# A change to a kernel

A Trainium2 kernel in raw Bass. Each change is traced through the code before it is run; then its result is given, and at the end why.

## The inputs

From the reference program:

~~~python
D_MODEL = 1024
BATCH = 1
SEQ = 256
DEPTH = 1
PLE_DIM = 256
MIX_WIDTH = D_MODEL
HG_WIDTH = D_MODEL // 2
HG_HEADS = 4
HG_DK = HG_WIDTH // HG_HEADS
HG_DV = HG_WIDTH // HG_HEADS
HG_CHUNK = 64
SB_WIDTH = MIX_WIDTH - HG_WIDTH
SB_HEADS = 8
SB_DH = SB_WIDTH // SB_HEADS
SB_BLOCK = 128
D_FF = -(-8 * D_MODEL // (3 * 256)) * 256
IN_COLS = 4 * HG_WIDTH + 3 * SB_WIDTH
EPS = 1e-6
D_MIX = D_MODEL
D_LRU = D_MIX // 2
LRU_HEADS = 8
LRU_HEAD_DIM = D_LRU // LRU_HEADS
CONV_WIDTH = 4
LRU_C = 8.0
D_GLA = D_MIX - D_LRU
GLA_HEADS = 4
GLA_DV = D_GLA // GLA_HEADS
GLA_DK = GLA_DV // 2
GLA_GATE_RANK = 16
GLA_GATE_NORM = 16.0
GLA_CHUNK = 64
N_GROUPS = 4
EXPERTS_PER_GROUP = 8
N_EXPERTS = N_GROUPS * EXPERTS_PER_GROUP
TOP_K = 2
D_EXPERT = D_MODEL // 2
MOE_BLOCK = 256
D_IN_PROJ = 2 * D_LRU + 2 * GLA_HEADS * GLA_DK + 2 * D_GLA + GLA_GATE_RANK
_drawn_inputs = setup_inputs
def setup_inputs(seed=0):
    out = dict(first_inputs(seed))
    for name, value in second_inputs(seed + 1).items():
        if name != "x":
            out[name + "_2"] = value
    return out
def setup_inputs(seed=0):
    import zlib
    import numpy as np
    out = dict(_drawn_inputs(seed))
    spreads = {}
    factors = {'conv_b_2': 3.393,
     'lru_br_2': 23.312,
     'lru_bi_2': 7.56,
     'gla_ba_2': 8.0,
     'b_coarse_2': 28.581,
     'b_fine_2': 8.0}
    for name, (base, spread) in spreads.items():
        noise = np.random.default_rng([zlib.crc32(name.encode()), seed]).standard_normal(out[name].shape)
        drawn = base * np.exp(spread * noise) if base else spread * noise
        out[name] = __import__('jax').numpy.asarray(drawn.astype(out[name].dtype))
    for name, factor in factors.items():
        out[name] = (out[name] * factor).astype(out[name].dtype)
    return out
~~~

## The kernel

This version passes the check below. Parts that the changes do not touch are left out, as marked.

~~~python
from contextlib import ExitStack
import concourse.bass as bass
from concourse import mybir
F32 = mybir.dt.float32
F32R = mybir.dt.float32r
I32 = mybir.dt.int32
U32 = mybir.dt.uint32
ALU = mybir.AluOpType
ACT = mybir.ActivationFunctionType
AX = mybir.AxisListType
P = 128
EPS = 1e-6
# ... lines 13 to 15 left out
def build_program(nc, d, out):
    T, D = d["x"].shape[1:]
    KT = D // P
    TT = T // P
    D_FF = d["w_down"].shape[1]
    IN1 = d["w_in"].shape[2]
# ... lines 22 to 24 left out
    HT = HW // P
# ... lines 26 to 35 left out
    NE, _, DE = d["w_gate_2"].shape[1:]
# ... lines 37 to 40 left out
    WIN = 32
# ... lines 42 to 44 left out
    CH = 2048
    assert (T, D, DE, NE) == (256, 1024, 512, 32) and HW == 512
    ctx = ExitStack()
    with ctx:
# ... lines 49 to 59 stand in the diff
            sqs += sq_pairs
            outs += out_tiles
        for layers in ((("proj1", IN1 // 512), ("proj2", IN2 // 512)),
# ... lines 63 to 72 left out
        done = 0
        for layer, n in (("wout1", 6), ("ffn", KT), ("pgate", 4), ("proj2", KT), ("wout2", 4)):
# ... lines 75 to 83 stand in the diff
        shared["yp_lo"] = ("yp_lo", 1)
        levels = 8
        for engine, steps in (
# ... lines 87 to 94 left out
                           ("e21_ready", 1), ("xs_out", 8), ("fin_sc", 2))),
# ... lines 96 to 102 stand in the diff
                           ("a2_ready", 1), ("lru_m", 1), ("u_ready", 1), ("lru_h", 4),
# ... lines 104 to 107 left out
                           ("perm_set", 2), ("fin_copy", 1), ("fin_sq", 2), ("fin_bias", 1), ("fin_mul", 4))),
# ... lines 109 to 116 stand in the diff
                          ("crow_done", 1), ("lg_done", 1), ("rank_done", 1), ("xs_done", 8),
                          ("comb_done", 1)))):
            done = 0
# ... lines 120 to 123 left out
        def sem(name):
            name, _ = shared.get(name, (name, 0))
            if name not in sems:
                sems[name] = ctx.enter_context(nc.semaphore(name))
            return sems[name]
        def with_float32r(name, shape):
            at = -(-nc.sbuf_base // 32) * 32
            plain = sb(name, shape)
            return plain, nc.alloc_sbuf_tensor_at(name + "_r", shape, F32R, offset=at)
        Wlo, Wlo_r = with_float32r("Wlo", [P, 6 * CH])
        Whi, Whi_r = with_float32r("Whi", [P, 6 * CH])
        slot = [Wlo[:, i * CH:(i + 1) * CH] for i in range(6)]
# ... lines 136 to 142 stand in the diff
                                          offset=nc.sbuf_base - KT * T * 4)
        hT = sb("hT", [P, KT * T])
        mixin = sb("mixin", [P, KT * T])
        G4 = sb("G4", [P, HT * T])
        T4, T4_r = with_float32r("T4", [P, HT * T])
        V4 = sb("V4", [P, TT * HW])
        SV4 = sb("SV4", [P, TT * HW])
        S4 = sb("S4", [P, HT * T])
        SX2 = sb("SX2", [P, HT * P])
        rms = sb("rms", [P, HT * T])
        uT = R24[:, 0:KT * T]
        sq = R24[:, KT * T:2 * KT * T]
        xk = R24[:, 2 * KT * T:3 * KT * T]
        mixT = Whi[:, 5 * CH:6 * CH]
        zb = Whi[:, 0:3072]
        lb_ = Whi[:, 3072:6144]
        ident = sb("ident", [P, P])
# ... lines 160 to 175 left out
        small = sb("small", [P, 64])
# ... lines 177 to 181 left out
        VO, at = {}, 0
# ... lines 183 to 186 left out
        def v(name, k=0):
            return vec[:, VO[name] + k:VO[name] + k + 1]
        bank = [ctx.enter_context(nc.psum_tensor(f"bank{i}", [P, 512], F32)) for i in range(4)]
        acc = ctx.enter_context(nc.psum_tensor("acc", [P, 4, 512], F32))
        bank += [acc[:, i, :] for i in range(4)]
        def tile(region, k, n=1):
            return region[:, k * T:(k + n) * T]
        def half(region, k, t):
            return region[:, k * T + t * P:k * T + (t + 1) * P]
# ... lines 196 to 206 left out
        def upto(name, value=1):
            _, before = shared.get(name, (name, 0))
            return sem(name), value + before
        def signal_free(e, engine):
            for name in FREE[engine]:
# ... lines 212 to 218 stand in the diff
        PROJ2_ORDER = (0, 1, 4, 5, 6, 7, 2, 3, 8, 9)
        IN2_FULL = IN2 // 256 * 256
        HALF = CH // 2
        def sp_load(sp, layer, i, j):
            name, w, _, sl = layer[:4]
            sp.dma_start(slot[sl[j]].rearrange("p (k n) -> p k n", k=KT),
                         w.rearrange("(k p) n -> p k n", p=P)[:, :, bass.ds(i * 512 + j * 256, 256)]
                         ).then_inc(sem(f"{name}_full{j}"), 16)
# ... lines 227 to 246 left out
        def act_hi(act, layer, i, j):
            name, sl, parts = layer[0], layer[3], layer[4]
            act.wait_ge(*upto(f"{name}_full{j}", i * 16 + 16))
            for h in range(2):
                c = slice(h * HALF, (h + 1) * HALF)
                act.activation(slot_r[parts[2 * j]][:, c], slot[sl[j]][:, c], ACT.Copy
                               ).then_inc(sem(f"{name}_hi{j}"), 1)
        def dve_lo(dve, layer, i, j):
            name, sl, parts = layer[0], layer[3], layer[4]
            for h in range(2):
                c = slice(h * HALF, (h + 1) * HALF)
                dve.wait_ge(*upto(f"{name}_hi{j}", i * 2 + (h + 1)))
                dve.tensor_tensor(slot_r[parts[2 * j + 1]][:, c], slot[sl[j]][:, c],
                                  slot_r[parts[2 * j]][:, c].bitcast(F32), ALU.subtract
                                  ).then_inc(sem(f"{name}_lo{j}"), 1)
        def act_first(act, layer):
            for j in range(2):
                act_hi(act, layer, 0, j)
        def dve_first(dve, layer):
            for j in range(2):
                dve_lo(dve, layer, 0, j)
# ... lines 268 to 284 left out
        def act_source(act, name, src, at, ready):
            for b in range(4):
                ready(b)
                act.activation(tile(R24_r[:, at[0]:at[0] + KT * T], 2 * b, 2), tile(src, 2 * b, 2),
                               ACT.Copy).then_inc(sem(f"{name}_src_hi"), 1)
# ... lines 290 to 296 left out
        def pe_chunk(pe, b, parts, at, name, ready=None, between=None):
# ... lines 298 to 331 left out
        def rms_of(name):
            at = {"nsb": T, "npost": 2 * T, "nfpost": 2 * T}.get(name, 0)
            return rms[:, at:at + T]
        def act_square(act, name, b, src, dst):
            act.activation(tile(dst, 2 * b, 2), src, ACT.Square).then_inc(sem(f"{name}_sq"), 1)
# ... lines 337 to 355 left out
        NORM_BANK = {"npost": 6, "nffn": 7, "nfpost": 7, "nmix2": 7}
        BAND = T // 4
        def token_rms(name):
            at = 2 * T + BAND * tuple(NORM_BANK).index(name)
            return rms[:, at:at + BAND]
        def token_ss(name):
# ... lines 362 to 367 stand in the diff
            for k in range(KT):
                if k % 2 == 0:
                    pe.wait_ge(*upto(f"{name}_sq", k // 2 + 1))
                for g in range(4):
                    mm = pe.matmul(token_ss(name)[g * 32:(g + 1) * 32, :], ones[:, 0:32],
                                   tile(squares, k)[:, g * BAND:(g + 1) * BAND],
                                   start=(k == 0), stop=(k == KT - 1))
            mm.then_inc(sem(f"{name}_ss"), 1)
        def pe_token_row(pe, name):
            pe.wait_ge(*upto(f"{name}_rinv"))
            for g in range(4):
# ... lines 379 to 384 stand in the diff
        def dve_token_rinv(dve, name):
            dve.wait_ge(*upto(f"{name}_rms"))
            dve.reciprocal(token_rms(name), token_rms(name)).then_inc(sem(f"{name}_rinv"), 1)
        def dve_rinv(dve, name):
            dve.wait_ge(*upto(f"{name}_rms"))
            dve.reciprocal(rms_of(name), rms_of(name)).then_inc(sem(f"{name}_rinv"), 1)
        def dve_norm(dve, name, src, gain, dst, n):
            dve_rinv(dve, name)
            dve.wait_ge(*upto(f"{name}_rinv"))
            for k in range(n):
# ... lines 395 to 400 stand in the diff
        og_sq = projR[:, 0:HT * T]
        og_rms, og_scale = rms[:, 0:T], acc[:, :, 0:T]
        pick = ntri_ge
# ... lines 404 to 464 left out
        sil, hid = V4[2 * WIN:P, 0:256], V4[2 * WIN:P, 256:512]
# ... lines 466 to 512 left out
        NF = D_FF // 256
        ada_w = d["w_ada_2"][0].rearrange("(k p) n -> p k n", p=P)
        ADA_B = 6 * D // CH
# ... lines 516 to 520 left out
        ADA_REST = [(b, k) for k in range(KT) for b in range(1, ADA_B)]
# ... lines 522 to 532 left out
        def _(sp):
# ... lines 534 to 552 left out
            for j in range(2):
                sp.wait_ge(*upto(f"proj1_lo{j}", IN1 // 512 * 2))
# ... lines 555 to 559 left out
            def ada_rest(m):
                b, k = ADA_REST[m]
                if m >= 2:
                    sp.wait_ge(*upto("ada_mac", m - 1))
                sp.dma_start(ada_raw[m % 2], ada_w[:, k, b * CH:(b + 1) * CH]
# ... lines 565 to 576 stand in the diff
                if i:
                    sp.wait_ge(*upto("down_lo", i))
                sp.dma_start(slot[4].rearrange("p (k n) -> p k n", k=2),
                             ffn_d[:, bass.ds(i * 2, 2), :]).then_inc(sem("down_full"), 16)
# ... lines 581 to 590 left out
            for i in range(NF - 1):
                if 2 <= 2 * i < len(ADA_REST):
# ... lines 593 to 603 stand in the diff
                         ).then_inc(sem("pproj_full"), 16)
# ... lines 605 to 612 stand in the diff
                for r in range(2):
# ... lines 614 to 619 left out
            for c in range(4):
# ... lines 621 to 626 stand in the diff
                row = slot[9][j * 32:j * 32 + 1, (b - 1) * 512:b * 512]
# ... lines 628 to 850 left out
        def _(act):
# ... lines 852 to 926 left out
                    act.activation(lb_[:, part], zb[:, part], ACT.Abs).then_inc(sem("sp"), 1)
# ... lines 928 to 933 left out
                                       ).then_inc(sem("sp"), 1)
# ... lines 935 to 940 left out
                                       ).then_inc(sem("sp"), 1)
# ... lines 942 to 946 left out
            for li in range(len(ALL_LEVELS) - 1):
                L = ALL_LEVELS[li]
# ... lines 949 to 973 left out
            for b in range(2):
                act.wait_ge(*upto("ohg_done", b + 1))
# ... lines 976 to 980 left out
            for b in range(2):
                act.wait_ge(*upto("osb_done", b + 1))
                for m in range(2):
                    k = 2 * b + m
                    act.activation(tile(R24_r, HT + k), bank[2 + b][:, m * T:(m + 1) * T], ACT.Copy,
                                   scale=v("sb_out_norm", k)).then_inc(sem("wout1_src_hi"), 1)
            for b in range(2):
                act.wait_ge(*upto("wout1_src_lo", 4 + 2 * b))
# ... lines 989 to 998 stand in the diff
# ... lines 999 to 1007 left out
            for b in range(4):
                act.wait_ge(*upto("h1_ready", b + 1))
                for k in range(2 * b, 2 * b + 2):
                    act.activation(tile(R24_r[:, SRC_HI[0]:SRC_HI[0] + KT * T], k), tile(hT, k), ACT.Copy,
                                   scale=v("ffn_pre_norm", k)).then_inc(sem("ffn_src_hi"), 1)
# ... lines 1013 to 1050 stand in the diff
            pp_out(2)
            def gate_out(i, j):
                act.activation(tile(mixT, 4 * i + 2 * j, 2), bank[pgate[5][j]][:, :], ACT.Sigmoid
                               ).then_inc(sem(f"pgate_out{j}"), 1)
            for j in range(2):
# ... lines 1056 to 1058 left out
                if j == 0:
                    act.wait_ge(*upto("pp_done", 2))
# ... lines 1061 to 1067 left out
                act_square(act, "nmix2", b, tile(hT, 2 * b, 2), xk)
            act.wait_ge(*upto("pgate_done1", 2))
            gate_out(1, 1)
            def shift(name, mod_tile):
                for k in range(KT):
                    act.wait_ge(*upto(f"{name}_out", k + 1))
                    act.activation(tile(uT, k), tile(uT, k), ACT.Identity,
                                   bias=modT[:, mod_tile + k:mod_tile + k + 1]
# ... lines 1076 to 1078 left out
            act_square(act, "nmix2", 3, tile(hT, 6, 2), xk)
            act.wait_ge(*upto("nmix2_ss"))
            act_token_root(act, "nmix2", token_ss("nmix2"))
            for k in range(KT):
# ... lines 1083 to 1088 stand in the diff
            def proj2_out(c):
                i, j = divmod(c, 2)
                at, func = PROJ2_ORDER[c], ACT.Silu if PROJ2_ORDER[c] >= 8 else ACT.Copy
# ... lines 1092 to 1103 left out
            act.activation(glr[:, :], bank[4][0:GATE_RANK, 0:T], ACT.Copy).then_inc(sem("glr_out"), 1)
# ... lines 1105 to 1181 left out
                act_square(act, "nffn2", b, tile(hT, 2 * b, 2), xk)
# ... lines 1183 to 1215 left out
                    def gate(w):
                        act.wait_ge(*upto("gu_done", before + (1 if w is None else w + 1)))
                        act.activation(sil, gu_bank(w)[0:2 * WIN, 0:256], ACT.Silu
                                       ).then_inc(sem("sil"), 1)
# ... lines 1220 to 1256 left out
        def _(pe):
# ... lines 1258 to 1395 left out
                    mm.then_inc(sem("ohg_done"), 1)
# ... lines 1397 to 1406 left out
                    mm.then_inc(sem("osb_done"), 1)
            pe_norm(pe, "nhg", HT, xk, bank[7][:, 0:T])
            def wout1_chunk(i, j, first=False):
# ... lines 1410 to 1413 left out
                for part in range(2):
# ... lines 1415 to 1424 left out
                    if part == 0 and i == 1 and j == 1:
                        mm.then_inc(sem("mix_first"), 1)
# ... lines 1427 to 1439 left out
            pe_token_row(pe, "npost")
# ... lines 1441 to 1491 stand in the diff
                        mm = pe.matmul(bank[PP_BANKS[b]][:, m * T:(m + 1) * T],
                                       slot[5][:, k * D + (2 * b + m) * P:k * D + (2 * b + m + 1) * P],
                                       tile(pT, k), start=(k == 0), stop=(k == PLE // P - 1))
# ... lines 1495 to 1507 stand in the diff
                pe.wait_ge(*upto(f"pgate_lo{j}", i * 2 + 2))
# ... lines 1509 to 1513 left out
            pp(3).then_inc(sem("pp_done"), 1)
# ... lines 1515 to 1517 left out
            pe.wait_ge(*upto("ada_mac", len(ADA_REST)))
            for b in range(1, ADA_B):
                pe.wait_ge(*upto(f"pgate_out{b - 1}", 2))
                for j in range(4):
                    mm = pe.matmul(bank[ADA_BANK[b]][32 * j:32 * j + 32, :], ones[:, 0:32],
                                   ada_sum[b][:, j * 512:(j + 1) * 512], start=True, stop=True,
                                   skip_group_check=True)
# ... lines 1525 to 1755 left out
                        mm.then_inc(sem("gu_done"), 1)
# ... lines 1757 to 1774 left out
                        mm.then_inc(sem("yw_done"), 1)
# ... lines 1776 to 1790 left out
        def _(dve):
# ... lines 1792 to 1800 left out
                        op0=ALU.mult, op1=ALU.subtract).then_inc(sem("x_lo"), 1)
# ... lines 1802 to 1878 left out
            def grow(li):
                L = ALL_LEVELS[li]
# ... lines 1881 to 1899 left out
            def collect(n, b0, mask):
# ... lines 1901 to 1903 left out
                for b in range(2):
# ... lines 1905 to 1908 left out
                    else:
                        L = LEVELS[mask]
# ... lines 1911 to 1956 left out
            def per_token(ap):
                return ap.rearrange("p (n t) -> p n t", t=T)
            def rinv_of(name):
                return rms_of(name).unsqueeze(1).to_broadcast([P, 2, T])
# ... lines 1961 to 1970 left out
            for b in range(2):
                dve.wait_ge(*upto("wout1_src_hi", 4 + 2 * b))
                for m in range(2):
                    k = 2 * b + m
                    dve.scalar_tensor_tensor(
                        out=tile(R24_r[:, KT * T:2 * KT * T], HT + k), in0=bank[2 + b][:, m * T:(m + 1) * T],
                        scalar=v("sb_out_norm", k), in1=tile(R24_r, HT + k).bitcast(F32),
                        op0=ALU.mult, op1=ALU.subtract).then_inc(sem("wout1_src_lo"), 1)
            def lo(raw, hi, dst, name, count):
                dve.wait_ge(*upto(f"{name}_hi", count))
                dve.tensor_tensor(dst, raw, hi.bitcast(F32), ALU.subtract
                                  ).then_inc(sem(f"{name}_lo"), 1)
            def mix_out(c):
                i, j = divmod(c, 2)
                dve.wait_ge(*upto("mix_first") if c == 3 else upto(f"wout1_done{j}", i + 1))
# ... lines 1986 to 1996 left out
# ... lines 1997 to 2008 stand in the diff
            dve.wait_ge(*upto("npost_bc"))
            def staged(first, second):
# ... lines 2011 to 2017 left out
            def h1(b):
# ... lines 2019 to 2023 left out
                dve.tensor_tensor(tile(hT, 2 * b, 2), tile(hT, 2 * b, 2), tile(mixT, 2 * b, 2), ALU.add
                                  ).then_inc(sem("h1_ready"), 1)
            src_hi, src_lo = (R24_r[:, a:a + KT * T] for a in SRC_HI)
            def ffn_source(b):
                for k in range(2 * b, 2 * b + 2):
                    dve.wait_ge(*upto("ffn_src_hi", k + 1))
                    dve.scalar_tensor_tensor(out=tile(src_lo, k), in0=tile(hT, k),
# ... lines 2031 to 2049 stand in the diff
                dve.wait_ge(*upto(f"ada_raw{m % 2}", 16 * (m // 2 + 1)))
                if k == 0:
                    ins = dve.tensor_scalar(total, raw, c, None, ALU.mult)
                else:
                    dve.wait_ge(*upto("ada_mac", m - 1))
                    ins = dve.scalar_tensor_tensor(out=total, in0=raw, scalar=c, in1=total,
# ... lines 2056 to 2083 stand in the diff
                                         op0=ALU.add, op1=ALU.mult).then_inc(sem(ready), 1)
# ... lines 2085 to 2090 left out
            dve.tensor_tensor(lru[:, HT:2 * HT], lru[:, HT:2 * HT], lru[:, 0:HT], ALU.subtract
                              ).then_inc(sem("lam_v"), 1)
# ... lines 2093 to 2127 stand in the diff
                dve.tensor_tensor(tile(mixT, 2 * b, 2), tile(mixT, 2 * b, 2), tile(xk, 2 * b, 2),
# ... lines 2129 to 2491 left out
                                          ).then_inc(sem("hid"), 1)
# ... lines 2493 to 2581 left out
~~~

## The check

Each version is built for the chip and then run in the instruction-level simulator with its race detector on. The run must end, and the outputs must be finite and agree with the reference within bounds. A version can fail by a data race, a semaphore race, a deadlock, NaN or inf, wrong values, a read of memory that it has not written, or a refusal by the build. The simulator fills memory that was never written with NaN and refuses most reads of bytes that still belong to an earlier tile.

## Change 1, to the kernel above

~~~diff
--- before.py
+++ after.py
@@ -49,11 +49,13 @@
         def sb(name, shape, dt=F32):
             return ctx.enter_context(nc.sbuf_tensor(name, shape, dt))
         shared, sqs, outs = {}, 0, 0
-        for n, (norm, sq_pairs, out_tiles) in enumerate((
+        parts = {"ss": 0, "rms": 0, "rinv": 0}
+        for norm, sq_pairs, out_tiles in (
                 ("n1", 0, 0), ("nhg", 2, 0), ("nsb", 2, 0), ("npost", 4, KT), ("nffn", 4, 0),
-                ("nfpost", 4, KT), ("nmix2", 4, KT), ("nffn2", 4, KT))):
-            for part in ("ss", "rms", "rinv"):
-                shared[f"{norm}_{part}"] = (f"norm_{part}", n)
+                ("nfpost", 2, 2), ("nmix2", 4, KT), ("nffn2", 4, KT)):
+            for part in parts:
+                shared[f"{norm}_{part}"] = (f"norm_{part}", parts[part])
+                parts[part] += 1 if norm != "nfpost" else 0 if part == "ss" else TT
             if sq_pairs:
                 shared[f"{norm}_sq"] = ("norm_sq", sqs)
             shared[f"{norm}_out"] = ("norm_out", outs)
@@ -75,9 +77,9 @@
             for part in ("hi", "lo"):
                 shared[f"{layer}_src_{part}"] = (f"src_{part}", done)
             done += n
-        FREE = {"act": ["proj1_out0", "proj1_out1", "wout1_out0", "wout1_out1", "gate_scaled"],
+        FREE = {"act": ["proj1_out0", "proj1_out1", "wout1_out0", "wout1_out1"],
                 "dve": ["hid_ready"],
-                "pe": ["down_done", "gu_done", "yw_done"]}
+                "pe": ["down_done", "tr_done", "gu_done", "yw_done"]}
         for names in FREE.values():
             for name in names:
                 shared.setdefault(name, (name, 1))
@@ -96,7 +98,7 @@
                 ("dve_a", (("x_lo", 8), ("lbd_ready", 1), ("csil_ready", 1), ("crep_ready", 8), ("f_ready", 4),
                            ("q_ready", 1), ("k_ready", 4), ("hgate_ready", 4), ("z_out", 8),
                            ("sx_ready", 8), ("hg_mul", 2), ("mix_out", 4),
-                           ("h1_ready", 4), ("up_first", 1), ("r_sq", 1), ("ffn_row", 1), ("yss", 1), ("h2_ready", 4),
+                           ("h1_ready", 4), ("ffn_col", 1), ("q_col", 3), ("y_tok", 1), ("h2_ready", 8),
                            ("h3_ready", 4))),
                 ("dve_b", (("gs_ready", 1), ("lam_v", 3), ("conv0", 8), ("gs2_ready", 1), ("conv1", 8), ("ls_ready", 1),
                            ("b64_ready", 8), ("b256_ready", 2), ("la_ready", 4), ("gi_ready", 1),
@@ -109,8 +111,8 @@
                 ("pool_a", (("lv_zero", 1),)),
                 ("pe_a", (("gT_done", 1), ("xT_done", 4), ("vT_done", 1), ("pT_done", 1), ("vtok_done", 4), ("z_done", 8),
                           ("lv_done", levels + 1), ("sx_done", 8),
-                          ("ohg_done", 2), ("osb_done", 2), ("mix_first", 1), ("npost_bc", 1), ("nffn_bc", 1),
-                          ("pp_first", 1), ("y_done", 4), ("pp_second", 1), ("nfpost_bc", 1), ("pp_done", 2),
+                          ("ohg_done", 2), ("osb_done", 2), ("mix_first", 1), ("npost_bc", 1), ("nffn_col", 1),
+                          ("pp_first", 1), ("y_done", TT), ("pp_second", 1), ("yT_done", 4), ("pp_done", 2),
                           ("nmix2_bc", 1))),
                 ("pe_b", (("glr_done", 1), ("ga_done", 1), ("lgate_done", 2), ("gl_done", 6),
                           ("gv_done", 2), ("og_done", 2), ("og_ss", 1), ("og_rows", 1),
@@ -136,7 +138,8 @@
         slot += [Whi[:, i * CH:(i + 1) * CH] for i in range(6)]
         slot_r = [Wlo_r[:, i * CH:(i + 1) * CH] for i in range(6)]
         slot_r += [Whi_r[:, i * CH:(i + 1) * CH] for i in range(6)]
-        projR = sb("projR", [P, (IN1 // P) * T])
+        projR, projR_r = with_float32r("projR", [P, (IN1 // P) * T])
+        slot_r.append(projR_r[:, 0:CH])
         xs_low = projR
         R24, R24_r = with_float32r("R24", [P, 3 * KT * T])
         w3_gate = nc.alloc_sbuf_tensor_at("w3_gate", [P, 2 * KT * T], F32,
@@ -212,7 +215,7 @@
                 e.drain().then_inc(sem(name), 1)
         SRC_LO, SRC_HI = (0, KT * T), (KT * T, 2 * KT * T)
         proj1 = ("proj1", d["w_in"][0], IN1 // 256, (0, 1), (6, 7, 8, 9), (0, 1), SRC_LO)
-        wout1 = ("wout1", d["w_out"][0], D // 256, (2, 3), (4, 5, 9, 10), None, SRC_LO)
+        wout1 = ("wout1", d["w_out"][0], D // 256, (2, 3), (4, 5, 10, 12), None, SRC_LO)
         pgate = ("pgate", d["ple_gate"][0], D // 256, (2, 3), (6, 7, 8, 9), (2, 3), SRC_LO)
         proj2 = ("proj2", d["w_in_2"][0], IN2 // 256, (0, 1), (10, 4, 6, 7), (0, 1), SRC_HI)
         wout2 = ("wout2", d["w_out_2"][0], D // 256, (2, 3), (5, 8, 9, 11), (2, 3), SRC_LO)
@@ -362,6 +365,8 @@
             return bank[NORM_BANK[name]][:, T:T + BAND]
         def token_row(name):
             return acc[:, :, T + BAND:T + 2 * BAND]
+        def token_col(name):
+            return bank[NORM_BANK[name]][:, T + BAND:T + BAND + TT]
         def banded(ap):
             return ap.rearrange("p (g n) -> p g n", g=4)
         def pe_token_norm(pe, name, squares):
@@ -379,6 +384,14 @@
                 mm = pe.matmul(token_row(name)[:, g, :], pick[g * 32:(g + 1) * 32, :],
                                token_rms(name)[g * 32:(g + 1) * 32, :], start=True, stop=True)
             mm.then_inc(sem(f"{name}_bc"), 1)
+        def pe_token_col(pe, name):
+            pe.wait_ge(*upto(f"{name}_rinv"))
+            for g in range(4):
+                at = (g % 2) * BAND
+                mm = pe.matmul(token_col(name)[at:at + BAND, g // 2:g // 2 + 1],
+                               token_rms(name)[g * 32:(g + 1) * 32, :], pick[g * 32:(g + 1) * 32, 0:1],
+                               start=True, stop=True)
+            mm.then_inc(sem(f"{name}_col"), 1)
         def act_token_root(act, name, src):
             act.activation(token_rms(name), src, ACT.Sqrt, bias=epsc[:, :], scale=1.0 / D
                            ).then_inc(sem(f"{name}_rms"), 1)
@@ -395,6 +408,20 @@
                 dve.scalar_tensor_tensor(out=tile(dst, k), in0=tile(src, k), scalar=gain(k),
                                          in1=rms_of(name), op0=ALU.mult, op1=ALU.mult
                                          ).then_inc(sem(f"{name}_out"), 1)
+        r_col, q_col, y_ss, y_f = (small[:, 32 + i * TT:32 + (i + 1) * TT] for i in range(4))
+        GU_RAW = {"gate": slot[0], "up": slot[1]}
+        GU_HI, GU_LO = (Whi_r[:, a * CH:(a + 2) * CH] for a in (0, 2))
+        def gu_raw(name, h):
+            return GU_RAW[name][:, h * HALF:(h + 1) * HALF].rearrange("p (k n) -> p k n", n=256)
+        def gu_part(part, name, h):
+            at = ("gate", "up").index(name) * 256
+            return part[:, h * CH:(h + 1) * CH].rearrange("p (k n) -> p k n", n=512)[:, :, at:at + 256]
+        y_tok = mixT
+        YT_BANKS = (2, 3, 4, 5)
+        def y_banks(t, h=0, n=2):
+            return acc[:, 2 * t + h:2 * t + h + n, :]
+        def y_part(t, h=0, n=2):
+            return y_tok[:, t * D + h * 512:t * D + (h + n) * 512].rearrange("p (g n) -> p g n", g=n)
         XC = V4[:, :]
         A8 = mixin[:, HT * T:2 * HT * T]
         gel, th = mixin[:, 0:HT * T], projR[:, 0:HT * T]
@@ -565,12 +592,12 @@
                              ).then_inc(sem(f"ada_raw{m % 2}"), 16)
             def ffn_load_gate(i):
                 if i:
-                    sp.wait_ge(*upto("gate_lo", i))
+                    sp.wait_ge(*upto("gate_lo", 2 * i))
                 sp.dma_start(slot[0].rearrange("p (k n) -> p k n", k=KT),
                              ffn_g[:, :, bass.ds(i * 256, 256)]).then_inc(sem("gate_full"), 16)
             def ffn_load_up(i):
                 if i:
-                    sp.wait_ge(*upto("up_lo", i))
+                    sp.wait_ge(*upto("up_lo", 2 * i))
                 sp.dma_start(slot[1].rearrange("p (k n) -> p k n", k=KT),
                              ffn_g[:, :, bass.ds(i * 256 + D_FF, 256)]).then_inc(sem("up_full"), 16)
             def ffn_load_down(i):
@@ -593,11 +620,10 @@
                     ada_rest(2 * i)
                 if i + 2 < NF:
                     ffn_load_gate(i + 2)
+                    ffn_load_up(i + 2)
                 if 2 <= 2 * i < len(ADA_REST):
                     ada_rest(2 * i + 1)
                 ffn_load_down(i + 1)
-                if i + 2 < NF:
-                    ffn_load_up(i + 2)
             sp.wait_ge(*upto("ada_mac", len(ADA_REST)))
             sp.dma_start(slot[5].rearrange("p (k n) -> p k n", k=PLE // P),
                          d["ple_proj"][0].rearrange("(k p) n -> p k n", p=P)
@@ -605,8 +631,8 @@
             sp.wait_ge(*upto("wout1_lo0", 4))
             sp.wait_ge(*upto("wout1_lo1", 4))
             sp_dense(sp, pgate)
-            sp.wait_ge(*upto("gate_lo", NF))
-            sp.wait_ge(*upto("up_lo", NF))
+            sp.wait_ge(*upto("gate_lo", 2 * NF))
+            sp.wait_ge(*upto("up_lo", 2 * NF))
             sp.wait_ge(*upto("bd_zero", 2))
             for dst, w in ((wrb, "lru_wr_2"), (wib, "lru_wi_2")):
                 wv = d[w][0].rearrange("(n two) i j -> two i n j", two=2)
@@ -621,6 +647,7 @@
                 proj2_load(sp, c)
             sp.wait_ge(*upto("pgate_lo0", 4))
             sp.wait_ge(*upto("pgate_lo1", 4))
+            sp.wait_ge(*upto("pgate_done1", 2))
             sp_first(sp, wout2)
             sp.wait_ge(*upto("ada_row", ADA_B))
             for n, (b, j) in enumerate(((1, 2), (1, 3), (2, 0), (2, 1))):
@@ -989,10 +1016,13 @@
                 act_square(act, "nsb", b, bank[2 + b][:, :], xk[:, HT * T:])
             root_table(act)
             act_root(act, "nhg", bank[7][:, 0:T], HW)
-            act.wait_ge(*upto("gate_full", 16))
-            act.activation(slot_r[6], slot[0], ACT.Copy).then_inc(sem("gate_hi"), 1)
-            act.wait_ge(*upto("up_full", 16))
-            act.activation(slot_r[8], slot[1], ACT.Copy).then_inc(sem("up_hi"), 1)
+            def gate_up_hi(i, h):
+                for name in ("gate", "up"):
+                    act.wait_ge(*upto(f"{name}_full", i * 16 + 16))
+                    act.activation(gu_part(GU_HI, name, h), gu_raw(name, h), ACT.Copy
+                                   ).then_inc(sem(f"{name}_hi"), 1)
+            gate_up_hi(0, 0)
+            gate_up_hi(0, 1)
             for j in range(2):
                 act.wait_ge(*upto(f"wout1_done{j}", 1))
                 act_hi(act, wout1, 1, j)
@@ -1013,38 +1043,56 @@
                 act_square(act, "nffn", b, tile(hT, 2 * b, 2), uT)
             act.wait_ge(*upto("nffn_ss"))
             act_token_root(act, "nffn", token_ss("nffn"))
-            def ffn_parts(i, last):
-                act.wait_ge(*upto("gate_done", i + 1))
+            def ffn_parts(i, banks=(0, 1), between=None, last=False):
                 if not last:
-                    act.wait_ge(*upto("gate_full", i * 16 + 32))
-                    act.activation(slot_r[6], slot[0], ACT.Copy).then_inc(sem("gate_hi"), 1)
-                act.wait_ge(*upto("gate_scaled", i + 1))
-                act.activation(S4[:, 0:512], S4[:, 0:512], ACT.Silu).then_inc(sem("silu_ready"), 1)
-                act.wait_ge(*upto("down_full", i * 16 + 16))
-                act.wait_ge(*upto("down_done", i))
-                act.activation(slot_r[10], slot[4], ACT.Copy).then_inc(sem("down_hi"), 1)
-                act.wait_ge(*upto("hid_ready", i + 1))
-                act.activation(T4_r[:, 0:512], S4[:, 512:1024], ACT.Copy).then_inc(sem("hid_hi"), 1)
+                    act.wait_ge(*upto("gu_part", i * 2 + 1))
+                    gate_up_hi(i + 1, 0)
+                if between:
+                    between()
+                act.wait_ge(*upto("gu_part", i * 2 + 2))
+                act.wait_ge(*upto("hid_ready", i * 2))
+                for t in range(TT):
+                    act.activation(S4[:, t * 256:(t + 1) * 256], bank[banks[t]][:, 0:256], ACT.Silu,
+                                   scale=r_col[:, t:t + 1]).then_inc(sem("silu_ready"), 1)
                 if not last:
-                    act.wait_ge(*upto("up_full", i * 16 + 32))
-                    act.wait_ge(*upto("up_done", i + 1))
-                    act.activation(slot_r[8], slot[1], ACT.Copy).then_inc(sem("up_hi"), 1)
-            with act.Fori(0, NF - 1) as i:
-                ffn_parts(i, False)
-            ffn_parts(NF - 1, True)
-            act_first(act, pgate)
+                    gate_up_hi(i + 1, 1)
+                    act.wait_ge(*upto("down_full", i * 16 + 16))
+                    act.wait_ge(*upto("down_done", i))
+                    act.activation(slot_r[10], slot[4], ACT.Copy).then_inc(sem("down_hi"), 1)
+                else:
+                    act.wait_ge(*upto("down_full", i * 16 + 16))
+                    act.activation(slot_r[8], slot[4], ACT.Copy).then_inc(sem("down_hi"), 1)
+                    act_hi(act, pgate, 0, 0)
+                    act.wait_ge(*upto("down_done", i))
+                act.wait_ge(*upto("tr_done", i + 1))
+                act.activation(T4_r[:, 0:512], bank[2][:, :], ACT.Copy).then_inc(sem("hid_hi"), 1)
+            ffn_parts(0, (2, 3), lambda: act.wait_ge(*upto("ffn_col")))
+            with act.Fori(1, NF - 1) as i:
+                ffn_parts(i)
+            ffn_parts(NF - 1, last=True)
             root_table(act)
             def pp_out(b):
                 act.activation(tile(xk, 2 * b, 2), bank[PP_BANKS[b]][:, :], ACT.Copy
                                ).then_inc(sem("pp_out"), 1)
             act.wait_ge(*upto("pp_first"))
             pp_out(0)
-            for b in range(4):
-                act.wait_ge(*upto("y_done", b + 1))
-                act_square(act, "nfpost", b, bank[2 + b][:, :], uT)
-            act.wait_ge(*upto("yss"))
-            act_token_root(act, "nfpost", token_rms("nfpost"))
-            act_source(act, "pgate", hT, SRC_LO, lambda b: act.wait_ge(*upto("h2_ready", b + 1)))
+            def y_root(t):
+                act.wait_ge(*upto("y_done", t + 1))
+                act.activation(uT[:, t * D:(t + 1) * D].rearrange("p (g n) -> p g n", g=2), y_banks(t),
+                               ACT.Square, accum_out=y_ss[:, t:t + 1]).then_inc(sem("nfpost_sq"), 1)
+                act.wait_ge(*upto("nfpost_sq", t + 1))
+                act.activation(y_f[:, t:t + 1], y_ss[:, t:t + 1], ACT.Sqrt, bias=q_col[:, t:t + 1],
+                               scale=1.0 / D).then_inc(sem("nfpost_rms"), 1)
+                act.wait_ge(*upto("nfpost_rinv", t + 1))
+            act.wait_ge(*upto("q_col", 3))
+            y_root(0)
+            act.activation(y_part(0), y_banks(0), ACT.Copy, scale=y_f[:, 0:1]
+                           ).then_inc(sem("nfpost_out"), 1)
+            y_root(1)
+            act.activation(y_part(1, 0, 1), y_banks(1, 0, 1), ACT.Copy, scale=y_f[:, 1:2]
+                           ).then_inc(sem("nfpost_out"), 1)
+            act_hi(act, pgate, 0, 1)
+            act_source(act, "pgate", hT, SRC_LO, lambda b: act.wait_ge(*upto("h2_ready", 2 * b + 2)))
             act.wait_ge(*upto("pp_second"))
             pp_out(1)
             act.wait_ge(*upto("pp_done", 1))
@@ -1083,6 +1131,7 @@
                 act.wait_ge(*upto("nmix2_out", k + 1))
                 act.activation(tile(R24_r[:, SRC_HI[0]:SRC_HI[0] + KT * T], k), tile(uT, k), ACT.Identity,
                                bias=modT[:, k:k + 1]).then_inc(sem("proj2_src_hi"), 1)
+            act.wait_ge(*upto("pgate_lo1", 4))
             for b in range(1, ADA_B):
                 act.wait_ge(*upto("ada_summed", b))
                 act.activation(mod_row(b), bank[ADA_BANK[b]][:, :], ACT.Copy).then_inc(sem("ada_row"), 1)
@@ -1441,51 +1490,73 @@
             spare(2, 2)
             def ffn_ready(k):
                 pe.wait_ge(*upto("ffn_src_lo", k + 1))
-            def gate(i, ready=None):
-                pe.wait_ge(*upto("gate_lo", i + 1))
-                pe.wait_ge(*upto("gate_scaled", i))
-                pe_chunk(pe, bank[0], (6, 7), SRC_HI, "gate_done", ready)
-            def up(i, between=None, halves=None):
-                if not halves:
-                    pe.wait_ge(*upto("up_lo", i + 1))
-                pe.wait_ge(*upto("hid_ready", i))
-                pe_chunk(pe, bank[1], (8, 9), SRC_HI, "up_done", halves, between)
-            def down(i, first, last):
+            ffn_hi, ffn_lo = (R24_r[:, a:a + KT * T] for a in SRC_HI)
+            def gate_up(i, banks, free=None, ready=None, between=None):
+                for h in range(2):
+                    pe.wait_ge(*upto("gate_lo", i * 2 + (h + 1)))
+                    pe.wait_ge(*upto("up_lo", i * 2 + (h + 1)))
+                    if h == 0 and free is not None:
+                        pe.wait_ge(*upto("hid_ready", free))
+                    if h == 1 and between:
+                        between()
+                    for k in range(4 * h, 4 * h + 4):
+                        if ready:
+                            ready(k)
+                        w_hi, w_lo = (part[:, k * 512:(k + 1) * 512] for part in (GU_HI, GU_LO))
+                        for t in range(TT):
+                            o = bank[banks[t]][:, :]
+                            x_hi, x_lo = (half(x, k, t) for x in (ffn_hi, ffn_lo))
+                            pe.matmul(o, x_hi, w_hi, start=(k == 0), stop=False)
+                            pe.matmul(o, x_hi, w_lo, start=False, stop=False)
+                            mm = pe.matmul(o, x_lo, w_hi, start=False, stop=(k == KT - 1))
+                    mm.then_inc(sem("gu_part"), 1)
+            def hid_transposes(i):
+                pe.wait_ge(*upto("hid_ready", i * 2 + 2))
+                if not (isinstance(i, int) and i == 0):
+                    pe.wait_ge(*upto("hid_lo", i))
+                for f in range(2):
+                    for t in range(TT):
+                        at = 512 + t * 256 + f * P
+                        mm = pe.transpose(bank[2][:, f * T + t * P:f * T + (t + 1) * P], S4[:, at:at + P],
+                                          ident[:, :])
+                mm.then_inc(sem("tr_done"), 1)
+            def down(i, parts=(10, 11), first=False, last=False):
                 pe.wait_ge(*upto("down_lo", i + 1))
                 pe.wait_ge(*upto("hid_lo", i + 1))
-                for k in range(2):
-                    x_hi, x_lo = T4_r[:, k * T:(k + 1) * T], T4_r[:, 512 + k * T:512 + (k + 1) * T]
-                    for m in range(KT):
-                        o = bank[2 + m // 2][:, (m % 2) * T:(m % 2 + 1) * T]
-                        c = slice(k * D + m * P, k * D + (m + 1) * P)
-                        pe.matmul(o, slot_r[10][:, c], x_hi,
-                                  start=(first and k == 0 and m % 2 == 0), stop=False,
+                w_hi, w_lo = (slot_r[p] for p in parts)
+                def products(t, k):
+                    x_hi, x_lo = (T4_r[:, a + k * T + t * P:a + k * T + (t + 1) * P] for a in (0, 512))
+                    for h in range(2):
+                        o = acc[:, 2 * t + h, :]
+                        c = slice(k * D + h * 512, k * D + (h + 1) * 512)
+                        pe.matmul(o, x_hi, w_hi[:, c], start=(first and k == 0), stop=False,
                                   skip_group_check=True)
-                        pe.matmul(o, slot_r[10][:, c], x_lo, start=False, stop=False,
-                                  skip_group_check=True)
-                        mm = pe.matmul(o, slot_r[11][:, c], x_hi, start=False,
-                                       stop=(last and k == 1), skip_group_check=True)
-                        if last and k == 1 and m % 2 == 1:
-                            mm.then_inc(sem("y_done"), 1)
-                if not last:
+                        pe.matmul(o, x_hi, w_lo[:, c], start=False, stop=False, skip_group_check=True)
+                        mm = pe.matmul(o, x_lo, w_hi[:, c], start=False, stop=(last and k == 1),
+                                       skip_group_check=True)
+                    return mm
+                if last:
+                    for t in range(TT):
+                        for k in range(2):
+                            mm = products(t, k)
+                        mm.then_inc(sem("y_done"), 1)
+                else:
+                    for k in range(2):
+                        for t in range(TT):
+                            mm = products(t, k)
                     mm.then_inc(sem("down_done"), 1)
+            gate_up(0, (2, 3), ready=ffn_ready)
+            pe_token_norm(pe, "nffn", uT)
             pe.wait_ge(*upto("wout1_out0", 2))
             pe.wait_ge(*upto("wout1_out1", 2))
-            gate(0, ffn_ready)
-            pe_token_norm(pe, "nffn", uT)
-            def up_halves(k):
-                if k == 0:
-                    pe.wait_ge(*upto("up_first"))
-                if k == HT:
-                    pe.wait_ge(*upto("up_lo", 1))
-            up(0, lambda: pe_token_row(pe, "nffn"), up_halves)
-            gate(1)
-            down(0, True, False)
-            up(1)
+            gate_up(1, (0, 1), ready=lambda k: pe_token_col(pe, "nffn") if k == 2 else None,
+                    between=lambda: hid_transposes(0))
+            down(0, first=True)
+            hid_transposes(1)
             with pe.Fori(1, NF - 1) as i:
-                gate(i + 1)
-                down(i, False, False)
-                up(i + 1)
+                gate_up(i + 1, (0, 1), free=i * 2 + 2)
+                down(i)
+                hid_transposes(i + 1)
             def pp(b):
                 for m in range(2):
                     for k in range(PLE // P):
@@ -1495,13 +1566,22 @@
                 return mm
             pe.wait_ge(*upto("pproj_full", 16))
             pe.wait_ge(*upto("pT_ready"))
-            pe.wait_ge(*upto("hid_ready", NF))
+            pe.wait_ge(*upto("hid_ready", 2 * NF))
             pp(0).then_inc(sem("pp_first"), 1)
-            down(NF - 1, False, True)
-            pe_token_norm(pe, "nfpost", uT)
+            down(NF - 1, (8, 9), last=True)
+            def y_transposes(t):
+                for k in range(KT):
+                    at = (k % 2) * T + t * P
+                    mm = pe.transpose(bank[YT_BANKS[k // 2]][:, at:at + P],
+                                      y_tok[:, t * D + k * P:t * D + (k + 1) * P], ident[:, :])
+                    if t == TT - 1 and k % 2 == 1:
+                        mm.then_inc(sem("yT_done"), 1)
+            pe.wait_ge(*upto("nfpost_out", 1))
+            y_transposes(0)
             pp(1).then_inc(sem("pp_second"), 1)
-            pe.wait_ge(*upto("nfpost_out", KT))
-            pe_token_row(pe, "nfpost")
+            pe.wait_ge(*upto("nfpost_out", 2))
+            pe.wait_ge(*upto("y_tok"))
+            y_transposes(1)
             pe.wait_ge(*upto("pp_out", 1))
             pp(2).then_inc(sem("pp_done"), 1)
             def pgate_chunk(i, j, ready=None):
@@ -1997,12 +2077,20 @@
                 dve.tensor_tensor(tile(mixT, 2 * c, 2), tile(mixT, 2 * c, 2), T4[:, 0:512], ALU.add
                                   ).then_inc(sem("mix_out"), 1)
             dve_rinv(dve, "nhg")
-            lo(slot[0], slot_r[6], slot_r[7], "gate", 1)
+            def gate_up_lo(name, i, h):
+                dve.wait_ge(*upto(f"{name}_hi", 2 * i + h + 1))
+                dve.tensor_tensor(gu_part(GU_LO, name, h), gu_raw(name, h),
+                                  gu_part(GU_HI, name, h).bitcast(F32), ALU.subtract
+                                  ).then_inc(sem(f"{name}_lo"), 1)
+            gate_up_lo("gate", 0, 0)
+            gate_up_lo("gate", 0, 1)
             dve_lo(dve, wout1, 1, 0)
             dve_rinv(dve, "nsb")
             dve.wait_ge(*upto("nsb_rinv"))
             mix_out(0)
             dve_lo(dve, wout1, 1, 1)
+            gate_up_lo("up", 0, 0)
+            gate_up_lo("up", 0, 1)
             for c in range(1, 4):
                 mix_out(c)
             dve_token_rinv(dve, "npost")
@@ -2031,19 +2119,17 @@
                                              scalar=v("ffn_pre_norm", k), in1=tile(src_hi, k).bitcast(F32),
                                              op0=ALU.mult, op1=ALU.subtract).then_inc(sem("ffn_src_lo"), 1)
             staged(h1, ffn_source)
-            dve.wait_ge(*upto("up_hi", 1))
-            for h, done in enumerate(("up_first", "up_lo")):
-                c = slice(h * HALF, (h + 1) * HALF)
-                dve.tensor_tensor(slot_r[9][:, c], slot[1][:, c], slot_r[8][:, c].bitcast(F32), ALU.subtract
-                                  ).then_inc(sem(done), 1)
             dve_token_rinv(dve, "nffn")
-            dve.wait_ge(*upto("nffn_rinv"))
-            ffn_rr = rms[:, T:T + BAND]
-            dve.tensor_tensor(ffn_rr, token_rms("nffn"), token_rms("nffn"), ALU.mult).then_inc(sem("r_sq"), 1)
-            lo(slot[0], slot_r[6], slot_r[7], "gate", 2)
-            dve.wait_ge(*upto("nffn_bc"))
-            dve.tensor_copy(banded(rms_of("nffn")), token_row("nffn")).then_inc(sem("ffn_row"), 1)
-            dve.wait_ge(*upto("ffn_row"))
+            gate_up_lo("gate", 1, 0)
+            gate_up_lo("up", 1, 0)
+            dve.wait_ge(*upto("nffn_col"))
+            dve.tensor_copy(r_col, token_col("nffn")).then_inc(sem("ffn_col"), 1)
+            dve.wait_ge(*upto("ffn_col"))
+            dve.tensor_tensor(q_col, r_col, r_col, ALU.mult).then_inc(sem("q_col"), 1)
+            dve.wait_ge(*upto("q_col", 1))
+            dve.reciprocal(q_col, q_col).then_inc(sem("q_col"), 1)
+            dve.wait_ge(*upto("q_col", 2))
+            dve.tensor_scalar(q_col, q_col, EPS, None, ALU.mult).then_inc(sem("q_col"), 1)
             def ada_mac(m, a, z):
                 b, k = ADA_REST[m]
                 raw, total, c = ada_raw[m % 2][:, a:z], ada_sum[b][:, a:z], csil[:, k:k + 1]
@@ -2056,28 +2142,31 @@
                                                    op0=ALU.mult, op1=ALU.add)
                 if z == CH:
                     ins.then_inc(sem("ada_mac"), 1)
-            def ffn_parts(i, last):
-                dve.wait_ge(*upto("gate_done", i + 1))
-                dve.wait_ge(*upto("hid_ready", i))
-                dve.tensor_tensor(per_token(S4[:, 0:512]), per_token(bank[0][:, :]), rinv_of("nffn"),
-                                  ALU.mult).then_inc(sem("gate_scaled"), 1)
+            def ffn_parts(i, banks=(0, 1), last=False):
                 m = 2 * (i - 1)
-                if 0 <= m < len(ADA_REST):
+                adds = 0 <= m < len(ADA_REST)
+                if i and not last:
+                    gate_up_lo("gate", i + 1, 0)
+                    gate_up_lo("up", i + 1, 0)
+                if adds:
                     ada_mac(m, 0, CH)
-                    ada_mac(m + 1, 0, HALF)
-                if i and not last:
-                    lo(slot[0], slot_r[6], slot_r[7], "gate", i + 2)
-                if 0 <= m < len(ADA_REST):
-                    ada_mac(m + 1, HALF, CH)
-                lo(slot[4], slot_r[10], slot_r[11], "down", i + 1)
-                dve.wait_ge(*upto("silu_ready", i + 1))
-                dve.wait_ge(*upto("up_done", i + 1))
-                dve.tensor_tensor(S4[:, 512:1024], S4[:, 0:512], bank[1][:, :], ALU.mult
-                                  ).then_inc(sem("hid_ready"), 1)
-                dve.wait_ge(*upto("hid_ready", i + 1))
-                lo(S4[:, 512:1024], T4_r[:, 0:512], T4_r[:, 512:1024], "hid", i + 1)
+                if i:
+                    dve.wait_ge(*upto("tr_done", i))
+                for t in range(TT):
+                    dve.wait_ge(*upto("silu_ready", 2 * i + t + 1))
+                    dve.tensor_tensor(S4[:, 512 + t * 256:512 + (t + 1) * 256], S4[:, t * 256:(t + 1) * 256],
+                                      bank[banks[t]][:, 256:512], ALU.mult).then_inc(sem("hid_ready"), 1)
                 if not last:
-                    lo(slot[1], slot_r[8], slot_r[9], "up", i + 2)
+                    gate_up_lo("gate", i + 1, 1)
+                    gate_up_lo("up", i + 1, 1)
+                if adds:
+                    ada_mac(m + 1, 0, CH)
+                if last:
+                    lo(slot[4], slot_r[8], slot_r[9], "down", i + 1)
+                    dve_lo(dve, pgate, 0, 0)
+                else:
+                    lo(slot[4], slot_r[10], slot_r[11], "down", i + 1)
+                lo(bank[2][:, :], T4_r[:, 0:512], T4_r[:, 512:1024], "hid", i + 1)
             def mod_gain(n, name, sc, ready):
                 dve.scalar_tensor_tensor(out=gs[:, n * KT:(n + 1) * KT], in0=modT[:, sc:sc + KT],
                                          scalar=1.0, in1=vec[:, VO[name]:VO[name] + KT],
@@ -2093,35 +2182,30 @@
             dve.wait_ge(*upto("lam_v", 2))
             dve.tensor_scalar(lru[:, 2 * HT:3 * HT], lru[:, HT:2 * HT], LRU_C, None, ALU.mult
                               ).then_inc(sem("lam_v"), 1)
-            for i in range(NF):
-                ffn_parts(i, i == NF - 1)
-            dve_first(dve, pgate)
-            for b in range(4):
-                dve.wait_ge(*upto("nfpost_sq", b + 1))
-                for m in range(2):
-                    k = 2 * b + m
-                    dve.scalar_tensor_tensor(out=tile(mixT, k), in0=bank[2 + b][:, m * T:(m + 1) * T],
-                                             scalar=v("ffn_post_norm", k), in1=rms_of("nffn"),
-                                             op0=ALU.mult, op1=ALU.mult).then_inc(sem("nfpost_out"), 1)
-            dve.wait_ge(*upto("nfpost_ss"))
-            dve.wait_ge(*upto("r_sq"))
-            dve.tensor_tensor(token_rms("nfpost"), token_ss("nfpost"), ffn_rr, ALU.mult).then_inc(sem("yss"), 1)
-            dve_token_rinv(dve, "nfpost")
-            dve.wait_ge(*upto("nfpost_out", KT))
-            dve.wait_ge(*upto("nfpost_bc"))
+            ffn_parts(0, (2, 3))
+            for i in range(1, NF):
+                ffn_parts(i, last=i == NF - 1)
+            def y_inverse(t):
+                dve.wait_ge(*upto("nfpost_rms", t + 1))
+                dve.reciprocal(y_f[:, t:t + 1], y_f[:, t:t + 1]).then_inc(sem("nfpost_rinv"), 1)
+            y_inverse(0)
+            y_inverse(1)
+            dve.wait_ge(*upto("nfpost_rinv", 2))
+            dve.tensor_scalar(y_part(1, 1, 1), y_banks(1, 1, 1), y_f[:, 1:2], None, ALU.mult
+                              ).then_inc(sem("y_tok"), 1)
             def h2(b):
-                pair = tile(mixT, 2 * b, 2).rearrange("p (k g n) -> p k g n", k=2, g=4)
-                dve.tensor_tensor(pair, pair, token_row("nfpost").unsqueeze(1).to_broadcast([P, 2, 4, BAND]),
-                                  ALU.mult).then_inc(sem("h2_part"), 1)
-                dve.wait_ge(*upto("h2_part", b + 1))
-                dve.tensor_tensor(tile(hT, 2 * b, 2), tile(hT, 2 * b, 2), tile(mixT, 2 * b, 2), ALU.add
-                                  ).then_inc(sem("h2_ready"), 1)
+                dve.wait_ge(*upto("yT_done", b + 1))
+                for k in range(2 * b, 2 * b + 2):
+                    dve.scalar_tensor_tensor(out=tile(hT, k), in0=bank[YT_BANKS[b]][:, (k % 2) * T:(k % 2 + 1) * T],
+                                             scalar=v("ffn_post_norm", k), in1=tile(hT, k), op0=ALU.mult,
+                                             op1=ALU.add).then_inc(sem("h2_ready"), 1)
             def pgate_source(b):
                 dve.wait_ge(*upto("pgate_src_hi", b + 1))
                 dve.tensor_tensor(tile(R24_r[:, KT * T:2 * KT * T], 2 * b, 2), tile(hT, 2 * b, 2),
                                   tile(R24_r, 2 * b, 2).bitcast(F32), ALU.subtract
                                   ).then_inc(sem("pgate_src_lo"), 1)
             staged(h2, pgate_source)
+            dve_lo(dve, pgate, 0, 1)
             def h3(b):
                 dve.wait_ge(*upto("pp_out", b + 1))
                 dve.wait_ge(*upto(f"pgate_out{b % 2}", b // 2 + 1))
~~~

### Trace

1. Hunks in order.
- `shared`: nfpost takes 2 sq, 2 out, 0 ss, TT rms and rinv counts.
- FREE: drops `gate_scaled`, adds `tr_done`.
- dve_a and pe_a lists: `ffn_col`, `q_col` 3, `y_tok`, `h2_ready` 8, `nffn_col`, `y_done` 2, `yT_done` 4.
- `projR_r` alias; `slot_r[12]` = projR_r[:, 0:2048].
- wout1 parts (4, 5, 10, 12) replace (4, 5, 9, 10).
- `token_col` (bank 7, columns 320:322); `pe_token_col`.
- `r_col`, `q_col`, `y_ss`, `y_f` in small[:, 32:40]; GU_HI = slots 6, 7; GU_LO = slots 8, 9; `y_tok` = mixT (slot 11); YT_BANKS 2 to 5; `y_banks` = banks 4 to 7.
- SP: gate and up waits doubled, up load moved, wait on `pgate_done1`.
- ACT: `gate_up_hi`, new `ffn_parts`, `y_root`, wait on `pgate_lo1`.
- PE: `gate_up`, `hid_transposes`, new `down`, `y_transposes`.
- DVE: `gate_up_lo`, column statistics, new `ffn_parts`, `y_inverse`, `h2`.

2. Counts. D_FF = 2816, NF = 11, TT = 2. `gate_lo`, `up_lo`, `gu_part`, `silu_ready` and `hid_ready` each rise by 2 per trip and end at 22, matching the `2 * NF` waits. `q_col` 3, `h2_ready` 4 × 2 = 8, `yT_done` 4 (k = 1, 3, 5, 7), `y_done` 2, `nfpost_sq` 2, `nfpost_out` 2, `nfpost_rms` 2, `nfpost_rinv` 2. nfpost no longer runs `pe_token_norm`, so ss adds 0. Every count agrees with its list. In trip 0 ACT waits `hid_ready` 0, which FREE pre-increments, as it does `down_done` 0.

3. Early halves. ACT runs `gate_up_hi(0, 0)` and `(0, 1)` before wout1's second chunk, writing slots 6 and 7. DVE writes slots 8 and 9. wout1 now keeps out of slot 9, so 6 to 9 are free of it. Slot 12 overlays projR[:, 0:2048]; DVE writes it as wout1's j = 1 lo part. The last readers of projR before wout1 stand in lines left out.

4. Is there a cycle in the prologue? PE `gate_up(0)` needs `up_lo` 2, which DVE gives before `mix_out(1)`. PE `gate_up(1)` needs `gate_lo` 3: ACT `gate_up_hi(1, 0)` waits `gu_part` 1 and `gate_full` 32, and SP loads gate 1 after `gate_lo` 2. DVE does `dve_token_rinv("nffn")`, then `gate_up_lo(.., 1, 0)`, then waits `nffn_col`. PE gives that at k = 2 of `gate_up(1)`, after `gate_lo` 3. `hid_transposes(0)` at h = 1 comes after waits for `gate_lo` 4 and `up_lo` 4. Those follow ACT's Silu and `gate_up_hi(1, 1)`, which need `ffn_col` and `gu_part` 2, both already reachable. The prologue runs through.

5. Steady trips. Trip i = 1: PE `gate_up(2, free=4)` needs `gate_lo` 5. ACT trip 1 waits `gu_part` 3, DVE trip 1 opens with `gate_up_lo(2, 0)`. `hid_ready` 4 follows `silu_ready` 4 and `tr_done` 1. ACT ends trip 1 on `tr_done` 2, which `hid_transposes(1)` gives before the loop. Trip 5: `down(5)` needs `hid_lo` 6, after `tr_done` 6 from the previous PE trip. Last trip: ACT waits `down_done` 10 and `tr_done` 11, both given in PE trip 9. SP trip i: up load i + 2 waits `up_lo` 2i + 4, given in DVE trip i before `ada_mac(m + 1)` and `down_lo` i + 1; no ring forms.

6. Weight halves. Half 0 of GU_HI is rewritten after `gu_part` 2i + 1, half 1 after 2i + 2. Matmuls complete in program order, per the Trainium skill, PSUM — Partial Sum Buffer, so the increment on the last matmul covers each half. GU_LO writes follow the `_hi` counts. In the last trip slot 8 is written after `gu_part` 22, and slot 9 after `down_hi` 11.

7. Bank 2 in the loop. `hid_transposes(i)` waits `hid_lo` i, which follows `hid_hi` i, so earlier readers are done. Trip 0 waits `hid_ready` 2, closing the gate/up readers. ACT's copy and DVE's `lo` are ordered by `hid_hi`. The T4_r rewrite follows `down_done` i.

8. Banks 0 and 1, Silu against the product. ACT reads bank[t][:, 0:256], DVE reads bank[t][:, 256:512] only after `silu_ready` 2i + t + 1. Each t has its own bank, so the two engines never meet there. S4[:, 0:512] is rewritten after `hid_ready` 2i; S4[:, 512:] after `tr_done` i.

9. `pe_token_col`. Can the four groups collide? lhsT starts at partitions 0, 32, 64, 96: four row tiles. With BAND = 64, g = 0 writes partitions 0:64 of column 320, g = 1 partitions 64:128 of column 320, g = 2 partitions 0:64 of column 321, g = 3 partitions 64:128 of column 321, all in bank 7. So g = 0 and g = 2 are different row tiles writing the same bank and the same quadrants, issued with no wait between them. The same page states that different row tiles may not access one bank together, that software must order them, and that at 1 to 2 columns the sums go silently wrong. `pe_token_row` differs: `token_row(name)[:, g, :]` gives each row tile its own bank. No line in `pe_token_col` separates g = 0 from g = 2. This is a bank conflict on printed lines. The `start=True` flags clear bits only, and nothing accumulates, so the data would otherwise stand.

10. Bank 7 afterwards. `down(0, first=True)` writes banks 4 to 7 after `hid_lo` 1, which DVE gives after its copy of `token_col`, separated by the wait on `ffn_col`. ACT's read of `token_ss("nffn")` precedes `nffn_rinv`, which `pe_token_col` awaits.

11. Tail. `y_root(0)` reads banks 4, 5 after `y_done` 1 while PE writes banks 6, 7. `y_part(0)` writes slot 11; its last reader is `down(9)`, covered by `down_done` 10. For t = 1 ACT reads bank 6 and DVE bank 7, both after `nfpost_rinv` 2. `y_transposes(0)` writes banks 4, 5 after `nfpost_out` 1, and bank 2 after `hid_lo` 11, awaited in `down(10)`. `h2(b)` reads bank YT_BANKS[b] after `yT_done` b + 1, while PE has moved to later banks. PP_BANKS is left out, so `pp(1)` and `pp(2)` cannot be placed. `act_hi(pgate, 0, 1)` writes slot 8 after `y_done` 2.

12. Values. y = r·y_raw, since only the gate is scaled by r. Normalising gives y_raw / sqrt(mean(y_raw²) + EPS / r²), and `q_col` = EPS / r². `y_ss` is written by `accum_out` before its read. Other users of `small` are left out.

13. Weighing. Counts, loops and the formula close. The fault on printed lines is step 9: row tiles 0 and 64, and 32 and 96, write one bank and quadrant unordered, met on every run before the second FFN trip ends. Slot 12, PP_BANKS and `small` stay undecided. The forecast is a PSUM bank conflict reported as a race.

Verdict before the run: it fails with a data race (chance of passing: 30 in 100).

### Result

The version failed with a data race.

~~~text
PsumBankConflict: PSUM bank conflict (core 0): PE WRITE(acc) and the earlier PE WRITE(acc) both use PSUM bank 7, partitions 0-31, and nothing orders them: the earlier instruction is PE instruction #1239 and engine PE is only synchronized with PE instructions through #1226. PSUM collision: two Tensor Engine matmuls from different row tiles (stationary operands at SBUF partitions 0 and 64, tiling mode 32x64) write the same PSUM bank quadrant (partitions 0-63 and 0-63) without ordering. The PE array runs different row tiles of one tiling mode concurrently; on trn2 this is NRT error 1004 (PSUM_COLLISION) at 4 or more fp32 columns per matmul and silently wrong sums at 1-2 columns.
Prior Instruction I-3054 :  PE Matmult wait:S[norm_rinv]>=5 out=[dt.float32@acc_set+1856:[[2048, 64], [1, 1]]] in=[dt.float32@ntri_ge_set:[[128, 32], [1, 1]], dt.float32@rms_set+576:[[1024, 32], [1, 64]]] start_tensor_calc=True stop_tensor_calc=True tile_size=(32, 64) tile_position=(0, 0) 
Current Instruction I-3056 :  PE Matmult out=[dt.float32@acc_set+1857:[[2048, 64], [1, 1]]] in=[dt.float32@ntri_ge_set+8192:[[128, 32], [1, 1]], dt.float32@rms_set+66112:[[1024, 32], [1, 64]]] start_tensor_calc=True stop_tensor_calc=True tile_size=(32, 64) tile_position=(64, 0) 
~~~

## Trying a fix

Step 9 found this fault: I-3054 is g = 0 and I-3056 is g = 2 of `pe_token_col`, stationary operands at partitions 0 and 64, both writing bank 7, partitions 0 to 63. A repair can order the row tiles; a completion count per matmul, awaited before the next, does so for all four.

~~~diff
--- before.py
+++ after.py
@@ -112,5 +112,5 @@
                 ("pe_a", (("gT_done", 1), ("xT_done", 4), ("vT_done", 1), ("pT_done", 1), ("vtok_done", 4), ("z_done", 8),
                           ("lv_done", levels + 1), ("sx_done", 8),
-                          ("ohg_done", 2), ("osb_done", 2), ("mix_first", 1), ("npost_bc", 1), ("nffn_col", 1),
+                          ("ohg_done", 2), ("osb_done", 2), ("mix_first", 1), ("npost_bc", 1), ("nffn_col", 4),
                           ("pp_first", 1), ("y_done", TT), ("pp_second", 1), ("yT_done", 4), ("pp_done", 2),
                           ("nmix2_bc", 1))),
@@ -389,8 +389,9 @@
             for g in range(4):
                 at = (g % 2) * BAND
-                mm = pe.matmul(token_col(name)[at:at + BAND, g // 2:g // 2 + 1],
-                               token_rms(name)[g * 32:(g + 1) * 32, :], pick[g * 32:(g + 1) * 32, 0:1],
-                               start=True, stop=True)
-            mm.then_inc(sem(f"{name}_col"), 1)
+                if g:
+                    pe.wait_ge(*upto(f"{name}_col", g))
+                pe.matmul(token_col(name)[at:at + BAND, g // 2:g // 2 + 1],
+                          token_rms(name)[g * 32:(g + 1) * 32, :], pick[g * 32:(g + 1) * 32, 0:1],
+                          start=True, stop=True).then_inc(sem(f"{name}_col"), 1)
         def act_token_root(act, name, src):
             act.activation(token_rms(name), src, ACT.Sqrt, bias=epsc[:, :], scale=1.0 / D
@@ -2123,5 +2124,5 @@
             gate_up_lo("gate", 1, 0)
             gate_up_lo("up", 1, 0)
-            dve.wait_ge(*upto("nffn_col"))
+            dve.wait_ge(*upto("nffn_col", 4))
             dve.tensor_copy(r_col, token_col("nffn")).then_inc(sem("ffn_col"), 1)
             dve.wait_ge(*upto("ffn_col"))
~~~

Each matmul of `pe_token_col` now starts after the one before it has completed, so no two row tiles meet in bank 7. The list gives `nffn_col` 4 steps and DVE waits for all 4, so later counts of `pe_a` shift together. PE waits only on its own earlier increments, so no cycle forms. The remaining risk is a second fault in the tail, which the first run never reached: `PP_BANKS` and `small` rest on left-out lines. Chance of passing: 66 in 100.

The patched version passed the check.

The run confirms that ordering the matmuls of `pe_token_col` clears the conflict in the simulator; the patched version was not run on a chip. The patch cures the fault but orders more than the quadrant rule needs: the wait before g = 2 alone, for a count of 2, would separate both pairs, since g = 3 is issued after it; the waits before g = 1 and g = 3 only order matmuls that write different quadrants or that this wait already orders. No run tested that single wait alone.

## Why change 1 failed

The deciding rule comes from the Trainium skill, PSUM — Partial Sum Buffer: different row tiles of one tiling mode may not write one bank and quadrant unordered, even at separate columns. It gives silently wrong sums for outputs of one or two columns, so a chip would be harmed. Before the change, the nffn statistic went through `pe_token_row`, whose `token_row(name)[:, g, :]` gives each row tile its own bank.

The trace in hindsight. The forecast was right, by the real cause. Step 9 decided it, and its reading of the addresses and the missing wait holds. Steps 3, 11 and 12 left slot 12, `PP_BANKS` and `small[:, 32:40]` open on left-out lines; step 2 rested on the unprinted calls of `signal_free` for the zero-valued waits. The patched version changes only `pe_token_col` and the count and wait of `nffn_col`, so those doubts raised no fault in the simulator, which settles nothing about the chip. The pair g = 1 and g = 3 was not run to a report.

To carry over. When matmuls take operand slices that start at different SBUF partitions, list the bank and output quadrants of each: two row tiles of one tiling mode that share a bank and quadrant need a wait or an explicit drain between them, or separate banks or quadrants, even where their columns differ.
